# A change to a kernel

A Trainium2 kernel in Tile for eight cores. Each change is traced through the code before it is run; then its result is given, and at the end why.

## The inputs

From the reference program:

~~~python
D_MODEL = 2048
BATCH = 1
SEQ = 512
DEPTH = 2
N_EVEN = (DEPTH + 1) // 2
N_ODD = DEPTH // 2
W_A = D_MODEL // 2
W_B = D_MODEL // 2
HEAD_DIM = 64
CONV_A = 3
CONV_B = 31
W_C = D_MODEL
POOL_WINDOWS = (2, 4, 8, 16)
N_POOL_GROUPS = len(POOL_WINDOWS)
G_C = W_C // N_POOL_GROUPS
EVEN_IN = 4 * W_A + 3 * W_B
ODD_IN = 2 * W_C
EPS = 1e-6
kernel_name = "hybrid_shortconv_conformer_pool_sandwich"
_drawn_inputs = setup_float32
def setup_float32(seed: int = 0) -> dict:
    key = jax.random.key(0)
    ks = jax.random.split(key, 24)
    f32 = jnp.float32
    def nrm(k, shape, scale):
        return jax.random.normal(k, shape, f32) * scale
    def gain(k, shape):
        return 1.0 + 0.05 * jax.random.normal(k, shape, f32)
    return {
        "x": jax.random.normal(ks[0], (BATCH, SEQ, D_MODEL), f32),
        "e_norm_pre": gain(ks[1], (N_EVEN, D_MODEL)),
        "e_norm_post": gain(ks[2], (N_EVEN, D_MODEL)),
        "e_w_in": nrm(ks[3], (N_EVEN, D_MODEL, EVEN_IN), D_MODEL ** -0.5),
        "e_a_conv": nrm(ks[4], (N_EVEN, CONV_A, W_A), CONV_A ** -0.5),
        "e_b_conv": nrm(ks[5], (N_EVEN, CONV_B, W_B), CONV_B ** -0.5),
        "e_b_conv_bias": nrm(ks[6], (N_EVEN, W_B), 0.02),
        "e_b_ln_g": gain(ks[7], (N_EVEN, W_B)),
        "e_b_ln_b": nrm(ks[8], (N_EVEN, W_B), 0.02),
        "e_w_out": nrm(ks[9], (N_EVEN, W_A + W_B, D_MODEL), (W_A + W_B) ** -0.5),
        "o_norm_pre": gain(ks[10], (N_ODD, D_MODEL)),
        "o_norm_post": gain(ks[11], (N_ODD, D_MODEL)),
        "o_w_in": nrm(ks[12], (N_ODD, D_MODEL, ODD_IN), D_MODEL ** -0.5),
        "o_c_w": nrm(ks[13], (N_ODD, N_POOL_GROUPS, G_C, G_C), G_C ** -0.5),
        "o_c_b": nrm(ks[14], (N_ODD, N_POOL_GROUPS, G_C), 0.02),
        "o_c_scale": gain(ks[15], (N_ODD, W_C)),
        "o_w_out": nrm(ks[16], (N_ODD, W_C, D_MODEL), W_C ** -0.5),
    }
def setup_float32(seed=0):
    import zlib
    import numpy as np
    out = dict(_drawn_inputs(seed))
    spreads = {}
    factors = {'e_b_conv_bias': 3.101, 'e_b_ln_b': 6.75}
    for name, (base, spread) in spreads.items():
        noise = np.random.default_rng([zlib.crc32(name.encode()), seed]).standard_normal(out[name].shape)
        drawn = base * np.exp(spread * noise) if base else spread * noise
        out[name] = __import__('jax').numpy.asarray(drawn.astype(out[name].dtype))
    for name, factor in factors.items():
        out[name] = (out[name] * factor).astype(out[name].dtype)
    return out
def setup_inputs():
    return {k: jnp.asarray(v).astype(jnp.bfloat16) for k, v in setup_float32(0).items()}
~~~

## The kernel

This version passes the check below.

~~~python
import contextlib
import ml_dtypes
import numpy as np
from concourse import mybir
import concourse.bass as bass
from concourse.libnrt import PhysicalAddress
from concourse.replica_groups import get_dma_mask_from_physical, logical_to_physical_core_id
AF = mybir.ActivationFunctionType
ALU = mybir.AluOpType
AX = mybir.AxisListType
ALL = ("core_a", "core_b", "hbm")
EPS = 1e-6
D = 2048
WB = 1024
def input_shard_spec():
    return {
        "e_norm_post": (None, ALL),
        "e_a_conv": (None, None, ALL),
        "e_b_conv": (None, None, ALL),
        "e_b_conv_bias": (None, ALL),
        "e_b_ln_g": (None, ALL),
        "e_b_ln_b": (None, ALL),
        "e_w_out": (None, None, ALL),
        "o_norm_pre": (None, ALL),
        "o_norm_post": (None, ALL),
        "o_c_w": (None, ("core_a", "core_b"), None, "hbm"),
        "o_c_b": (None, ("core_a", "core_b"), "hbm"),
        "o_c_scale": (None, ALL),
        "o_w_out": (None, None, ALL),
    }
def pool_bands():
    i, o = np.arange(128)[:, None], np.arange(128)[None, :]
    out = np.zeros((4, 128, 3, 128), np.float32)
    for g in range(4):
        w = 2 << g
        inside = ((i <= o) & (o - i < w)).astype(np.float32)
        out[g, :, 0] = inside / w - (i == o)
        out[g, :, 1] = (o - (i - 128) < w).astype(np.float32) / w
        out[g, :, 2] = inside / np.minimum(o + 1, w) - (i == o)
    return out.astype(ml_dtypes.bfloat16)
def tap_masks():
    k = np.arange(32)[:, None]
    shift, step = k % 4 == np.arange(4)[None, :], k // 4 == np.arange(8)[None, :]
    return np.concatenate([shift, step], 1).astype(ml_dtypes.bfloat16)
def kernel(tc, ins, outs):
    nc = tc.nc
    bf = mybir.dt.bfloat16
    f32 = mybir.dt.float32
    i32 = mybir.dt.int32
    x, out = ins["x"], outs[0]
    PSUM = bass.MemoryType.PSUM
    ET = mybir.EngineType
    SYNC = mybir.DependencyInfo(mybir.DependencyClass.Sync, mybir.DependencyReason.DATA)
    def after(inst, other):
        tc.add_manual_dep(inst.ins, other.ins.name, SYNC, reason="pace")
    with (
        tc.tile_pool(name="sb", bufs=1) as P,
        tc.tile_pool(name="wk", bufs=2) as W,
        tc.tile_pool(name="pacc", bufs=4, space=PSUM) as PA,
        tc.tile_pool(name="ptr", bufs=2, space=PSUM) as PT,
        tc.tile_pool(name="pms", bufs=2, space=PSUM) as PM,
    ):
        xt = P.tile([128, 4, 256], bf, name="xt")
        hT = [P.tile([128, 8, 4, 64], bf, name=f"hT{i}") for i in range(4)]
        w0 = [P.tile([128, 16, 128], bf, name=f"w0_{b}") for b in range(7)]
        wo0 = P.tile([128, 16, 256], bf, name="wo0")
        w1 = [P.tile([128, 16, 256], bf, name=f"w1_{b}") for b in range(2)]
        cw = P.tile([128, 4, 256], bf, name="cw")
        wo1 = P.tile([128, 16, 256], bf, name="wo1")
        xo = P.tile([128, 4, 256], bf, name="xo")
        gp0 = P.tile([128, 256], bf, name="gp0")
        gp1 = P.tile([128, 256], bf, name="gp1")
        g0r = P.tile([16, 128], bf, name="g0r")
        prm = P.tile([16, 128], bf, name="prm")
        wr = P.tile([32, 128], bf, name="wr")
        tapm = P.tile([32, 12], bf, name="tapm")
        uA = [P.tile([128, 8, 256], bf, name=f"uA{h}") for h in range(2)]
        uB = [P.tile([128, 8, 256], bf, name=f"uB{h}") for h in range(2)]
        h1 = [P.tile([128, 8, 2, 128], bf, name=f"h1_{q}") for q in range(4)]
        pp = [P.tile([128, 2, 128], bf, name=f"pp{q}") for q in range(4)]
        band = P.tile([128, 3, 128], bf, name="band")
        u1 = [hT[q].rearrange("p r k t -> p (r k t)") for q in range(4)]
        u1 = [t.rearrange("p (r c t) -> p r c t", r=8, c=2) for t in u1]
        orx = [P.tile([128, 8, 256], bf, name=f"orx{q}") for q in range(4)]
        lnr = [P.tile([128, 8, 4], f32, name=f"lnr{h}") for h in range(2)]
        ysr = [P.tile([128, 8, 4], f32, name=f"ysr{q}") for q in range(4)]
        zsr = [P.tile([128, 8, 1], f32, name=f"zsr{q}") for q in range(4)]
        warm = P.tile([128, 1], f32, name="warm")
        nc.vector.memset(warm[:], 0.0)
        nc.vector.memset(wr[:], 0.0)
        nc.vector.memset(prm[:], 0.0)
        dma = nc.sync.dma_start
        nc.scalar.dma_start(out=g0r[:], in_=ins["e_norm_pre"][0].rearrange("(k p) -> k p", p=128))
        nc.scalar.dma_start(out=wr[0:31], in_=ins["e_b_conv"][0])
        pid = nc.partition_id()
        nc.scalar.activation(warm[:], warm[:], AF.Silu)
        xv = x[0].rearrange("(t p) d -> p t d", p=128)
        wv = ins["e_w_in"][0].rearrange("(k p) (b n) -> p k b n", p=128, b=7)
        AX_, AB_, AC_, AZ_, BV_, BG_, BZ_ = range(7)
        xr = x[0].rearrange("(h t) (k j c) -> h j t k c", h=2, j=2, k=4)
        for h in range(2):
            dma(out=xt[64 * h : 64 * h + 64], in_=xr[h][:, bass.ds(pid * 32, 32)])
        def load_w0(b, k0, k1):
            return dma(out=w0[b][:, k0:k1], in_=wv[:, k0:k1, b, bass.ds(pid * 128, 128)])
        load_w0(BG_, 0, 8)
        load_w0(BG_, 8, 16)
        load_w0(BV_, 0, 4)
        gated = [load_w0(BV_, k, k + 4) for k in (4, 8, 12)]
        paced = gated[1:]
        for b in (AX_, AC_, BZ_, AZ_, AB_):
            if b in (AX_, AC_):
                paced.append(load_w0(b, 0, 8))
                paced.append(load_w0(b, 8, 16))
            else:
                paced.append(load_w0(b, 0, 16))
        paced.append(dma(out=xo[:], in_=xv[:, :, bass.ds(pid * 256, 256)]))
        wo0v = ins["e_w_out"][0].rearrange("(k p) n -> p k n", p=128)
        w1v = ins["o_w_in"][0].rearrange("(k p) (b n) -> p k b n", p=128, b=2)
        wo1v = ins["o_w_out"][0].rearrange("(k p) n -> p k n", p=128)
        for k0 in (8, 0):
            paced.append(dma(out=wo0[:, k0 : k0 + 8], in_=wo0v[:, k0 : k0 + 8]))
        for b in range(2):
            for k0 in (0, 8):
                paced.append(
                    dma(out=w1[b][:, k0 : k0 + 8], in_=w1v[:, k0 : k0 + 8, b, bass.ds(pid * 256, 256)])
                )
        cwv = ins["o_c_w"][0, 0].rearrange("(j k p) n -> p j k n", p=128, j=2)
        for j in range(2):
            paced.append(dma(out=cw[:, 2 * j : 2 * j + 2], in_=cwv[:, bass.ds((pid + j) % 2, 1)]))
        bands = nc.inline_tensor(pool_bands(), name="pool_bands")
        paced.append(dma(out=band[:], in_=bands[bass.ds(pid // 2, 1)]))
        for k0 in (0, 8):
            paced.append(dma(out=wo1[:, k0 : k0 + 8], in_=wo1v[:, k0 : k0 + 8]))
        for i in range(2, len(paced)):
            after(paced[i], paced[i - 2])
        last_loads = paced[-2:]
        ident = P.tile([128, 128], bf, name="ident")
        ones = P.tile([128, 256], bf, name="ones")
        mhalf = P.tile([128, 2], f32, name="mhalf")
        nc.vector.memset(ones[:], 1.0)
        nc.vector.memset(mhalf[:], -0.5)
        nc.gpsimd.affine_select(
            out=ident[:], in_=ones[:, 0:128], pattern=[[-1, 128]], compare_op=ALU.is_equal,
            fill=0.0, base=0, channel_multiplier=1,
        )
        def pw(dst, src):
            nc.gpsimd.tensor_tensor(out=dst, in0=src, in1=mhalf[0 : src.shape[0], 0 : src.shape[1]], op=ALU.pow)
        g0c = P.tile([128, 16], f32, name="g0c")
        xg = P.tile([128, 4, 4, 64], bf, name="xg")
        hx = [P.tile([128, 4, 64], bf, name=f"hx{i}") for i in range(4)]
        pair = P.tile([128, 64], f32, name="pair")
        for h in range(2):
            nc.vector.tensor_tensor(
                out=pair[:, 32 * h : 32 * h + 32], in0=ident[:, 64 * h : 64 * h + 32],
                in1=ident[:, 64 * h + 32 : 64 * h + 64], op=ALU.add,
            )
        def xnorm():
            pp = PM.tile([128, 512], f32, name="pm")
            nc.tensor.matmul(pp[:, 0:16], lhsT=g0r[:], rhs=ident[0:16, 0:16], start=True, stop=True)
            nc.vector.tensor_copy(g0c[:], pp[:, 0:16])
            ss = P.tile([128, 2], f32, name="ss")
            junk = [P.tile([128, 2, 256], bf, name=f"junk{i}") for i in range(2)]
            nc.scalar.activation(junk[0][:], xt[:, 0:2], AF.Square, scale=D ** -0.5, accum_out=ss[:, 0:1])
            nc.vector.tensor_tensor_reduce(
                out=junk[1][:], in0=xt[:, 2:4], in1=xt[:, 2:4], op0=ALU.mult, op1=ALU.add,
                scale=1.0 / D, scalar=0.0, accum_out=ss[:, 1:2],
            )
            ps = [PT.tile([128, 8, 64], f32, name="pT").rearrange("p a b -> p (a b)") for _ in range(2)]
            def tp(i):
                for kk in range(2):
                    nc.tensor.matmul(
                        ps[i // 2][:, (2 * (i % 2) + kk) * 128 :][:, 0:128], lhsT=xt[:, i, kk * 128 : kk * 128 + 128],
                        rhs=ident[:], start=True, stop=True,
                    )
            tp(0)
            tp(1)
            nc.tensor.matmul(pp[0:64, 16:18], lhsT=pair[:], rhs=ss[:], start=True, stop=True)
            tp(2)
            tp(3)
            ms = P.tile([64, 1], f32, name="ms")
            nc.vector.tensor_scalar(
                out=ms[:], in0=pp[0:64, 16:17], scalar1=pp[0:64, 17:18], scalar2=EPS, op0=ALU.add, op1=ALU.add
            )
            r = P.tile([64, 1], f32, name="r0")
            pw(r[:], ms[:])
            dr = P.tile([64, 64], bf, name="dr")
            def gain(i):
                nc.vector.tensor_tensor(
                    out=xg[:, i].rearrange("p (j k) (h t) -> p k h j t", j=2, h=2),
                    in0=ps[i // 2][:, (i % 2) * 256 : (i % 2) * 256 + 256].rearrange("p (k h j t) -> p k h j t", k=2, h=2, j=2),
                    in1=g0c[:, 4 * i : 4 * i + 4].rearrange("p (j k) -> p k j", j=2).unsqueeze(2).unsqueeze(4).to_broadcast([128, 2, 2, 2, 32]),
                    op=ALU.mult,
                )
            def scale(i):
                last = nc.vector.tensor_tensor(
                    out=hx[i][:], in0=xg[:, i], in1=pp[:, 64:128].unsqueeze(1).to_broadcast([128, 4, 64]), op=ALU.mult
                )
                bcast(
                    hT[i].rearrange("p r k t -> p r (k t)"), hx[i].rearrange("p k t -> p (k t)"),
                    "R p f -> S p R f", hT[i][:],
                )
                if i:
                    after(gated[i - 1], last)
            gain(0)
            nc.vector.tensor_scalar(out=dr[:], in0=ident[0:64, 0:64], scalar1=r[:, 0:1], scalar2=None, op0=ALU.mult)
            nc.tensor.matmul(pp[:, 64:128], lhsT=ones[0:64, 0:128], rhs=dr[:], start=True, stop=True)
            gain(1)
            scale(0)
            scale(1)
            gain(2)
            scale(2)
            gain(3)
            scale(3)
        def warmup():
            wp = PA.tile([128, 512], f32, name="acc")
            for i in range(18):
                nc.tensor.matmul(wp[:, 0:256], lhsT=ident[:], rhs=ones[:], start=True, stop=True)
        rows, todo = {}, []
        def param_loads():
            nrow = 0
            load = nc.gpsimd.dma_start
            load(out=tapm[:], in_=nc.inline_tensor(tap_masks(), name="tap_masks")[:, :])
            for name, ap in (
                ("bbias", ins["e_b_conv_bias"][:, :]),
                ("aconv", ins["e_a_conv"][0]),
                ("lng", ins["e_b_ln_g"][:, :]),
                ("lnb", ins["e_b_ln_b"][:, :]),
                ("g1", ins["o_norm_pre"][0].rearrange("(k p) -> k p", p=128)),
                ("cb", ins["o_c_b"][0, 0].rearrange("(k p) -> k p", p=128)),
                ("cs", ins["o_c_scale"][0].rearrange("(k p) -> k p", p=128)),
            ):
                n = ap.shape[0]
                rows[name] = nrow
                todo.append((prm[nrow : nrow + n, :], ap))
                nrow += n
            for dst, ap in todo[:3]:
                load(out=dst, in_=ap)
        def late_param_loads():
            for dst, ap in todo[3:]:
                nc.gpsimd.dma_start(out=dst, in_=ap)
            nc.gpsimd.dma_start(out=gp0[:], in_=ins["e_norm_post"][0].partition_broadcast(128))
            nc.gpsimd.dma_start(out=gp1[:], in_=ins["o_norm_post"][0].partition_broadcast(128))
        pc = P.tile([128, 16], f32, name="pc")
        wcol = P.tile([128, 32], bf, name="wcol")
        sel = P.tile([128, 32], bf, name="sel")
        wst = P.tile([128, 32, 32], bf, name="wst")
        dgA = P.tile([128, 3, 128], bf, name="dgA")
        wm = P.tile([32, 4, 4, 32], bf, name="wm")
        def tap_rows():
            for c in range(4):
                nc.vector.tensor_tensor(
                    out=wm[:, c], in0=wr[:, 32 * c : 32 * c + 32].unsqueeze(1).to_broadcast([32, 4, 32]),
                    in1=tapm[:, 0:4].unsqueeze(2).to_broadcast([32, 4, 32]), op=ALU.mult,
                )
            for s in range(4):
                nc.vector.tensor_scalar(
                    out=sel[32 * s : 32 * s + 32], in0=ident[32 * s : 32 * s + 32, 32 * s : 32 * s + 32],
                    scalar1=0.5, scalar2=None, op0=ALU.mult,
                )
        def params():
            pp = PM.tile([128, 512], f32, name="pm")
            for c in range(4):
                nc.tensor.matmul(
                    pp[:, 8 * c : 8 * c + 8], lhsT=wm[:, c].rearrange("k s m -> k (s m)"), rhs=tapm[:, 4:12],
                    start=True, stop=True,
                )
            nc.tensor.matmul(pp[:, 32:48], lhsT=prm[:], rhs=ident[0:16, 0:16], start=True, stop=True)
            nc.vector.tensor_copy(wcol[:], pp[:, 0:32])
            nc.vector.tensor_copy(pc[:], pp[:, 32:48])
            nc.vector.tensor_tensor(
                out=wst[:], in0=sel[:].unsqueeze(1).to_broadcast([128, 32, 32]),
                in1=wcol[:].unsqueeze(2).to_broadcast([128, 32, 32]), op=ALU.mult,
            )
            for j in range(3):
                nc.vector.tensor_scalar(
                    out=dgA[:, j], in0=ident[:], scalar1=col("aconv", j), scalar2=None, op0=ALU.mult
                )
        def col(name, i=0):
            c = rows[name] + i
            return pc[:, c : c + 1]
        yst = [P.tile([128, 4], f32, name=f"yst{q}") for q in range(4)]
        def xstat():
            for q in range(4):
                jk = W.tile([128, 256], bf, name="jk")
                nc.scalar.activation(jk[:], xo[:, q], AF.Square, scale=D ** -0.5, accum_out=yst[q][:, 3:4])
        glu = P.tile([128, 30 + 512], bf, name="glu")
        acx = P.tile([128, 2 + 512], bf, name="acx")
        nc.vector.memset(glu[:, 0:30], 0.0)
        nc.vector.memset(acx[:, 0:2], 0.0)
        im = [P.tile([128, 4, 284], bf, name=f"im{h}") for h in range(2)]
        for t in im:
            nc.vector.memset(t[96:128, :, 280:284], 0.0)
        def im2col(h):
            for c in range(4):
                eng = nc.gpsimd if c == 3 else nc.vector
                for s in range(4):
                    n = 284 if s < 3 else 283
                    eng.tensor_copy(
                        im[h][32 * s : 32 * s + 32, c, 0:n],
                        glu[32 * c : 32 * c + 32, 256 * h + s : 256 * h + s + n],
                    )
        ths = {}
        def gat(h, pg):
            ths[h] = P.tile([128, 256], bf, name=f"th{h}")
            nc.scalar.activation(ths[h][:], pg[:, 0:256], AF.Tanh, scale=0.5)
        def val(h, pv):
            nc.vector.scalar_tensor_tensor(
                out=glu[:, 30 + 256 * h : 286 + 256 * h], in0=ths[h][:], scalar=1.0, in1=pv[:, 0:256],
                op0=ALU.add, op1=ALU.mult,
            )
        cbt = [P.tile([128, 256], bf, name=f"cb{h}") for h in range(2)]
        def convB(h):
            ps = PA.tile([128, 512], f32, name="acc")
            for j in range(8):
                for c in range(4):
                    nc.tensor.matmul(
                        ps[32 * c : 32 * c + 32, 0:256], lhsT=wst[:, 8 * c + j], rhs=im[h][:, c, 4 * j : 4 * j + 256],
                        start=(j == 0), stop=(j == 7), tile_position=(0, 32 * c),
                    )
            sq = P.tile([128, 256], bf, name="sq", bufs=2)
            nc.scalar.activation(cbt[h][:], ps[:, 0:256], AF.Identity, bias=col("bbias"))
            nc.scalar.activation(sq[:], ps[:, 0:256], AF.Square, bias=col("bbias"))
            return sq
        def lnstat(h, sq):
            pst = PM.tile([128, 512], f32, name="pm")
            for tt in range(2):
                sl = slice(tt * 128, tt * 128 + 128)
                nc.tensor.matmul(pst[:, tt : tt + 1], lhsT=cbt[h][:, sl], rhs=ones[:, 0:1], start=True, stop=True)
                nc.tensor.matmul(pst[:, 2 + tt : 3 + tt], lhsT=sq[:, sl], rhs=ones[:, 0:1], start=True, stop=True)
            st = P.tile([128, 4], f32, name=f"lst{h}")
            nc.vector.tensor_copy(st[:], pst[:, 0:4])
            bcast(lnr[h][:], st[:], "R p f -> S p R f", lnr[h][:])
        def sum8(dst, src):
            nc.vector.tensor_reduce(out=dst, in_=src.rearrange("p r f -> p f r"), axis=AX.X, op=ALU.add)
        def lnscal(h):
            sm = W.tile([128, 4], f32, name="lsm")
            sum8(sm[:], lnr[h][:])
            mu = W.tile([128, 2], f32, name="lmu")
            nc.vector.tensor_scalar(out=mu[:], in0=sm[:, 0:2], scalar1=1.0 / WB, scalar2=None, op0=ALU.mult)
            ex = W.tile([128, 2], f32, name="lex")
            nc.vector.tensor_scalar(
                out=ex[:], in0=sm[:, 2:4], scalar1=1.0 / WB, scalar2=EPS, op0=ALU.mult, op1=ALU.add
            )
            m2 = W.tile([128, 2], f32, name="lm2")
            nc.vector.tensor_tensor(out=m2[:], in0=mu[:], in1=mu[:], op=ALU.mult)
            var = W.tile([128, 2], f32, name="lvar")
            nc.vector.tensor_tensor(out=var[:], in0=ex[:], in1=m2[:], op=ALU.subtract)
            nc.vector.tensor_scalar(out=var[:], in0=var[:], scalar1=EPS, scalar2=None, op0=ALU.max)
            a = W.tile([128, 2], f32, name="la")
            pw(a[:], var[:])
            b = W.tile([128, 2], f32, name="lb")
            nc.vector.scalar_tensor_tensor(
                out=b[:], in0=mu[:], scalar=-1.0, in1=a[:], op0=ALU.mult, op1=ALU.mult
            )
            dg = P.tile([128, 2, 2, 128], bf, name="ldg", bufs=2)
            for tt in range(2):
                for i, s in enumerate((a, b)):
                    nc.vector.tensor_scalar(
                        out=dg[:, i, tt], in0=ident[:], scalar1=s[:, tt : tt + 1], scalar2=None, op0=ALU.mult
                    )
            return dg
        def lnapply(h, dg, sbz):
            pb = PM.tile([128, 512], f32, name="pm")
            for i in range(2):
                nc.tensor.matmul(
                    pb[:, i * 256 : i * 256 + 256], lhsT=ones[:, 0:128], rhs=dg[:, i].rearrange("p t f -> p (t f)"),
                    start=True, stop=True,
                )
            t1 = P.tile([128, 256], f32, name="lt1", bufs=2)
            nc.vector.tensor_tensor(out=t1[:], in0=cbt[h][:], in1=pb[:, 0:256], op=ALU.mult)
            nc.vector.tensor_tensor(out=t1[:], in0=t1[:], in1=pb[:, 256:512], op=ALU.add)
            sy = P.tile([128, 256], bf, name="lsy", bufs=2)
            nc.scalar.activation(sy[:], t1[:], AF.Silu, scale=col("lng"), bias=col("lnb"))
            ub = P.tile([128, 256], bf, name=f"ub{h}")
            nc.vector.tensor_tensor(out=ub[:], in0=sy[:], in1=sbz[:], op=ALU.mult)
            bcast(uB[h][:], ub[:], "R p f -> S p R f", uB[h][:])
        def mm0(h, b, ks=range(16), ps=None):
            if ps is None:
                ps = PA.tile([128, 512], f32, name="acc")
            for k in ks:
                nc.tensor.matmul(
                    ps[:, 0:256].rearrange("p (r t) -> p r t", r=8), lhsT=w0[b][:, k], rhs=hT[k // 4][:, :, k % 4, 32 * h : 32 * h + 32],
                    start=(k == 0), stop=(k == 15),
                )
            return ps
        def silu_of(ps, name):
            t = P.tile([128, 256], bf, name=name, bufs=2)
            nc.scalar.activation(t[:], ps[:, 0:256], AF.Silu)
            return t
        saz = {}
        axs = {}
        def ax(h, ps):
            axs[h] = P.tile([128, 256], bf, name="axs", bufs=2)
            nc.scalar.copy(axs[h][:], ps[:, 0:256])
        def ac(h):
            ps = mm0(h, AC_)
            nc.vector.tensor_tensor(
                out=acx[:, 2 + 256 * h : 258 + 256 * h], in0=ps[:, 0:256], in1=axs[h][:], op=ALU.mult
            )
        def az(h):
            saz[h] = silu_of(mm0(h, AZ_), "saz")
        czs = {}
        def aconv(h):
            pca = PA.tile([128, 512], f32, name="acc")
            for j in range(3):
                nc.tensor.matmul(
                    pca[:, 0:256], lhsT=dgA[:, j], rhs=acx[:, 256 * h + j : 256 * h + j + 256],
                    start=(j == 0), stop=(j == 2),
                )
            czs[h] = P.tile([128, 256], bf, name="cz", bufs=2)
            nc.vector.tensor_tensor(out=czs[h][:], in0=pca[:, 0:256], in1=saz[h][:], op=ALU.mult)
        def ab(h, ps):
            ua = P.tile([128, 256], bf, name=f"ua{h}")
            nc.vector.tensor_tensor(out=ua[:], in0=ps[:, 0:256], in1=czs[h][:], op=ALU.mult)
            bcast(uA[h][:], ua[:], "R p f -> S p R f", uA[h][:])
        def bz(h):
            return silu_of(mm0(h, BZ_), "sbz")
        ygt = {}
        lps = {}
        def l0mm(q, ks):
            h, tt = q // 2, q % 2
            if q not in lps:
                lps[q] = PA.tile([128, 512], f32, name="acc")
            for k in ks:
                src = uA[h][:, k] if k < 8 else uB[h][:, k - 8]
                nc.tensor.matmul(
                    lps[q][:, 0:256], lhsT=src[:, tt * 128 : tt * 128 + 128], rhs=wo0[:, k],
                    start=(k == 8), stop=(k == 7),
                )
        B_ROWS, A_ROWS = range(8, 16), range(8)
        def l0st1(q):
            ps = lps[q]
            yg = P.tile([128, 256], bf, name=f"yg{q}")
            ygt[q] = yg
            nc.vector.tensor_tensor(out=yg[:], in0=ps[:, 0:256], in1=gp0[:], op=ALU.mult)
            jk = W.tile([128, 256], bf, name="jk")
            nc.scalar.activation(jk[:], ps[:, 0:256], AF.Square, scale=D ** -0.5, accum_out=yst[q][:, 0:1])
        def l0st2(q):
            st, yg = yst[q], ygt[q]
            jk2 = W.tile([128, 256], bf, name="jk2")
            nc.vector.tensor_tensor_reduce(
                out=jk2[:], in0=yg[:], in1=xo[:, q], op0=ALU.mult, op1=ALU.add,
                scale=2.0 / D, scalar=0.0, accum_out=st[:, 1:2],
            )
            jk3 = W.tile([128, 256], bf, name="jk3")
            nc.scalar.activation(jk3[:], yg[:], AF.Square, scale=D ** -0.5, accum_out=st[:, 2:3])
            bcast(ysr[q][:], st[:], "R p f -> S p R f", ysr[q][:])
        x1 = [P.tile([128, 256], f32, name=f"x1_{q}") for q in range(4)]
        vn = [P.tile([128, 256], bf, name=f"vn{q}") for q in range(4)]
        r1s, sms, r2s, es = {}, {}, {}, {}
        def h1a(q):
            sm = sms[q] = P.tile([128, 4], f32, name=f"ysm{q}")
            sum8(sm[:], ysr[q][:])
            ms = W.tile([128, 1], f32, name="yms")
            nc.vector.tensor_scalar(out=ms[:], in0=sm[:, 0:1], scalar1=EPS, scalar2=None, op0=ALU.add)
            r1s[q] = P.tile([128, 1], f32, name=f"yr1_{q}")
            pw(r1s[q][:], ms[:])
            rec = W.tile([128, 1], f32, name="yrec")
            nc.vector.reciprocal(rec[:], ms[:])
            e = es[q] = P.tile([128, 1], f32, name=f"ye{q}")
            nc.vector.scalar_tensor_tensor(
                out=e[:], in0=sm[:, 2:3], scalar=rec[:, 0:1], in1=sm[:, 3:4], op0=ALU.mult, op1=ALU.add
            )
        def h1b(q):
            b = W.tile([128, 1], f32, name="yb")
            nc.vector.scalar_tensor_tensor(
                out=b[:], in0=sms[q][:, 1:2], scalar=r1s[q][:, 0:1], in1=es[q][:], op0=ALU.mult, op1=ALU.add
            )
            nc.vector.tensor_scalar(out=b[:], in0=b[:], scalar1=0.0, scalar2=EPS, op0=ALU.max, op1=ALU.add)
            r2s[q] = P.tile([128, 1], f32, name=f"yr2_{q}")
            pw(r2s[q][:], b[:])
        hps, dgs = {}, {}
        def h1g(q):
            dg = dgs[q] = W.tile([128, 2, 128], bf, name="ydg")
            nc.vector.tensor_scalar(
                out=dg[:, 0], in0=ident[:], scalar1=r2s[q][:, 0:1], scalar2=None, op0=ALU.mult
            )
            nc.vector.tensor_scalar(
                out=dg[:, 1], in0=ident[:], scalar1=r1s[q][:, 0:1], scalar2=r2s[q][:, 0:1],
                op0=ALU.mult, op1=ALU.mult,
            )
        def h1m(q):
            yg, dg = ygt[q], dgs[q]
            hps[q] = [PT.tile([128, 8, 64], f32, name="pT").rearrange("p a b -> p (a b)") for _ in range(2)]
            for c in range(2):
                o = hps[q][c][:, 0:128]
                cs = slice(c * 128, c * 128 + 128)
                nc.tensor.matmul(o, lhsT=xo[:, q, cs], rhs=dg[:, 0], start=True, stop=False)
                nc.tensor.matmul(o, lhsT=yg[:, cs], rhs=dg[:, 1], start=False, stop=True)
        def h1d(q):
            h, qq = q // 2, q % 2
            ps = hps[q]
            hs = P.tile([128, 2, 128], bf, name=f"hs{q}")
            nc.scalar.mul(hs[:, 0], ps[0][:, 0:128], col("g1", 0))
            nc.vector.tensor_scalar(out=hs[:, 1], in0=ps[1][:, 0:128], scalar1=col("g1", 1), scalar2=None, op0=ALU.mult)
            bcast(h1[q][:], hs[:], "R p c f -> S p R c f", h1[q][:])
        def h1e(q):
            nc.vector.scalar_tensor_tensor(
                out=x1[q][:], in0=ygt[q][:], scalar=r1s[q][:, 0:1], in1=xo[:, q], op0=ALU.mult, op1=ALU.add
            )
        def vmm(q):
            ps = PA.tile([128, 512], f32, name="acc")
            for k in range(16):
                nc.tensor.matmul(
                    ps[:, 0:256], lhsT=h1[q][:, k // 2, k % 2], rhs=w1[0][:, k], start=(k == 0), stop=(k == 15)
                )
            i = nc.scalar.copy(vn[q][:], ps[:, 0:256])
            if q == 1:
                after(last_loads[0], i)
        pds = {}
        def p2p(dst_of, src, s, target_of, engines=(ET.Pool,)):
            for arm in tc.SwitchCoreId(list(engines), n=128):
                r = arm.logical % 8
                n = 0
                if target_of(r) != r:
                    phys = logical_to_physical_core_id(arm.logical - r + target_of(r))
                    pa = PhysicalAddress.from_phys(phys)
                    mask = get_dma_mask_from_physical(arm.pa.phys, phys)
                    cc.remote_dma(
                        dst_of(r), src, remote_sem=s, pid=pa.pnc, routing_id=pa.rid, dma_engine_mask=mask,
                        local_sem=psent,
                    )
                    n = mask.bit_count()
                yield r, n
        def pool(q):
            ps = PM.tile([128, 512], f32, name="pm")
            for c in range(2):
                o = ps[:, c * 128 : c * 128 + 128]
                cs = slice(c * 128, c * 128 + 128)
                nc.tensor.matmul(o, lhsT=vn[q][:, cs], rhs=band[:, 2 if q == 0 else 0], start=True, stop=(q == 0))
                if q:
                    nc.tensor.matmul(o, lhsT=vn[q - 1][:, cs], rhs=band[:, 1], start=False, stop=True)
            pd = pds[q] = P.tile([128, 2, 128], bf, name=f"pd{q}")
            nc.vector.tensor_copy(pd[:].rearrange("p c f -> p (c f)"), ps[:, 0:256])
            s = sem()
            for r, n in p2p(lambda r: pp[q][:], pd[:], s, lambda r: r ^ 1):
                cc.wait_inc(s, n, acquire=[pp[q][:]])
        zst = {}
        zps = {}
        def zmm(q, c):
            if c == 0:
                zst[q] = P.tile([128, 2, 128], bf, name=f"zs{q}")
                zps[q] = PA.tile([128, 512], f32, name="acc")
            ps, zs = zps[q], zst[q]
            for k in range(16):
                nc.tensor.matmul(
                    ps[:, c * 128 : c * 128 + 128], lhsT=w1[1][:, k, c * 128 : c * 128 + 128],
                    rhs=h1[q][:, k // 2, k % 2], start=(k == 0), stop=(k == 15),
                )
            if c == 1:
                nc.scalar.activation(zs[:].rearrange("p c f -> p (c f)"), ps[:, 0:256], AF.Silu)
                for i in range(2):
                    nc.scalar.mul(zs[:, i], zs[:, i], col("cs", i))
        def gmm(q):
            us = P.tile([128, 2, 128], bf, name=f"us{q}")
            ps = PM.tile([128, 512], f32, name="pm")
            for c in range(2):
                o = ps[:, c * 128 : c * 128 + 128]
                for k in range(4):
                    src = pds[q] if k < 2 else pp[q]
                    nc.tensor.matmul(
                        o, lhsT=cw[:, k, c * 128 : c * 128 + 128], rhs=src[:, k % 2],
                        start=(k == 0), stop=(k == 3),
                    )
            for c in range(2):
                nc.vector.scalar_tensor_tensor(
                    out=us[:, c], in0=ps[:, c * 128 : c * 128 + 128], scalar=col("cb", c), in1=zst[q][:, c],
                    op0=ALU.add, op1=ALU.mult,
                )
            bcast(u1[q][:], us[:], "R p c f -> S p R c f", u1[q][:])
        y1g = {}
        def l1out(q):
            ps = PA.tile([128, 512], f32, name="acc")
            st = P.tile([128, 1], f32, name=f"zst{q}")
            yg = y1g[q] = P.tile([128, 256], f32, name=f"y1g{q}")
            for k in range(16):
                nc.tensor.matmul(
                    ps[:, 0:256], lhsT=u1[q][:, k // 2, k % 2], rhs=wo1[:, k], start=(k == 0), stop=(k == 15)
                )
            jk = W.tile([128, 256], bf, name="jk")
            nc.scalar.activation(jk[:], ps[:, 0:256], AF.Square, scale=D ** -0.5, accum_out=st[:, 0:1])
            nc.vector.tensor_tensor(out=yg[:], in0=ps[:, 0:256], in1=gp1[:], op=ALU.mult)
            bcast(zsr[q][:], st[:], "R p f -> S p R f", zsr[q][:])
        def l1fin(q):
            sm = W.tile([128, 1], f32, name="zsm")
            sum8(sm[:], zsr[q][:])
            nc.vector.tensor_scalar(out=sm[:], in0=sm[:], scalar1=EPS, scalar2=None, op0=ALU.add)
            r = W.tile([128, 1], f32, name="zr")
            pw(r[:], sm[:])
            o = orx[q][:, 0]
            nc.vector.scalar_tensor_tensor(
                out=o, in0=y1g[q][:], scalar=r[:, 0:1], in1=x1[q][:], op0=ALU.mult, op1=ALU.add
            )
            s = sem()
            for rank, n in p2p(lambda r: orx[q][:, r], o, s, lambda r: 0, (ET.Pool, ET.SP)):
                assert n == (0 if rank == 0 else 16 if rank < 4 else 8)
                if rank == 0:
                    cc.wait_inc(s, 3 * 16 + 4 * 8, acquire=[orx[q][:]])
                    dma(out=out[0, q * 128 : q * 128 + 128, :].rearrange("p (r f) -> p r f", r=8), in_=orx[q][:])
                if q == 3:
                    cc.wait_inc(
                        psent, 4 * 16 + 4 * n, acquire_for_writing=[t[:] for t in pds.values()], block_collective=True
                    )
        S = []
        with tc.collective(
            replica_groups=[list(range(8))],
            shared_outs=[t[:] for g in (hT, uA, uB, h1, pp, orx, lnr, ysr, zsr) for t in g],
            sems=36,
        ) as cc:
            pool_sems = list(cc.sems)
            def sem():
                S.append(pool_sems[len(S)])
                return S[-1]
            sent = sem()
            psent = sem()
            sources = []
            def bcast(dst, src, pattern, whole):
                s = sem()
                cc.remote_dma_broadcast_einops(dst, src, remote_sem=s, repeat=pattern, local_sem=sent)
                sources.append(src)
                cc.wait_inc(s, 16, acquire=[whole])
            with tc.manual_schedule(engines={ET.PE, ET.DVE, ET.Activation, ET.Pool}):
                param_loads()
                xnorm()
                late_param_loads()
                tap_rows()
                warmup()
                g, v = [None, None], [None, None]
                for i in range(4):
                    ks = range(4 * i, 4 * i + 4)
                    for h in range(2):
                        g[h] = mm0(h, BG_, ks, g[h])
                    for h in range(2):
                        v[h] = mm0(h, BV_, ks, v[h])
                for h in range(2):
                    gat(h, g[h])
                for h in range(2):
                    val(h, v[h])
                    im2col(h)
                g = [None, None]
                for ks in (range(8), range(8, 16)):
                    for h in range(2):
                        g[h] = mm0(h, AX_, ks, g[h])
                for h in range(2):
                    ax(h, g[h])
                params()
                sq0 = convB(0)
                ac(0)
                lnstat(0, sq0)
                ac(1)
                sq1 = convB(1)
                ps = mm0(0, BZ_)
                dg0 = lnscal(0)
                sbz0 = silu_of(ps, "sbz")
                lnstat(1, sq1)
                lnapply(0, dg0, sbz0)
                az(0)
                xstat()
                dg1 = lnscal(1)
                aconv(0)
                ab(0, mm0(0, AB_))
                sbz1 = bz(1)
                lnapply(1, dg1, sbz1)
                az(1)
                aconv(1)
                l0mm(0, B_ROWS)
                l0mm(0, A_ROWS)
                l0st1(0)
                l0st2(0)
                ab(1, mm0(1, AB_))
                h1a(0)
                h1b(0)
                l0mm(1, B_ROWS)
                l0mm(1, A_ROWS)
                l0st1(1)
                l0st2(1)
                l0mm(2, B_ROWS)
                h1g(0)
                h1m(0)
                h1d(0)
                l0mm(3, B_ROWS)
                l0mm(2, A_ROWS)
                h1a(1)
                h1b(1)
                l0st1(2)
                l0st2(2)
                l0mm(3, A_ROWS)
                h1g(1)
                h1m(1)
                h1d(1)
                l0st1(3)
                l0st2(3)
                vmm(0)
                h1e(0)
                h1a(2)
                h1b(2)
                zmm(0, 0)
                h1g(2)
                h1a(3)
                zmm(0, 1)
                h1m(2)
                h1d(2)
                h1b(3)
                h1g(3)
                pool(0)
                vmm(1)
                h1m(3)
                h1d(3)
                h1e(1)
                zmm(1, 0)
                pool(1)
                zmm(1, 1)
                gmm(0)
                h1e(2)
                h1e(3)
                vmm(2)
                gmm(1)
                vmm(3)
                pool(2)
                l1out(0)
                pool(3)
                zmm(2, 0)
                zmm(2, 1)
                l1fin(0)
                gmm(2)
                zmm(3, 0)
                zmm(3, 1)
                gmm(3)
                l1out(1)
                l1out(2)
                l1fin(1)
                l1out(3)
                l1fin(2)
                l1fin(3)
            cc.wait_inc(
                sent, len(sources) * nc.gpsimd.remote_dma_broadcast_local_sem_inc,
                acquire_for_writing=sources, block_collective=True,
            )
~~~

## The check

Each version is built for the chip and then run in the instruction-level simulator with its race detector on. The run must end, and the outputs must be finite and agree with the reference within bounds. A version can fail by a data race, a semaphore race, a deadlock, NaN or inf, wrong values, a read of memory that it has not written, or a refusal by the build. The simulator fills memory that was never written with NaN and refuses most reads of bytes that still belong to an earlier tile. Tile gives a tile its slot at its first write; tiles of one tag take their slots in the order in which the code first writes them, while other ready work may be reordered; a deadlock over slots is found when the kernel is built.

## Change 1, to the kernel above

~~~diff
--- before.py
+++ after.py
@@ -14,6 +14,7 @@
 WB = 1024
 def input_shard_spec():
     return {
+        "x": (None, ALL, None),
         "e_norm_post": (None, ALL),
         "e_a_conv": (None, None, ALL),
         "e_b_conv": (None, None, ALL),
@@ -71,7 +72,8 @@
         gp0 = P.tile([128, 256], bf, name="gp0")
         gp1 = P.tile([128, 256], bf, name="gp1")
         g0r = P.tile([16, 128], bf, name="g0r")
-        prm = P.tile([16, 128], bf, name="prm")
+        prm = P.tile([8, 128], bf, name="prm")
+        prl = P.tile([8, 128], bf, name="prl")
         wr = P.tile([32, 128], bf, name="wr")
         tapm = P.tile([32, 12], bf, name="tapm")
         uA = [P.tile([128, 8, 256], bf, name=f"uA{h}") for h in range(2)]
@@ -89,22 +91,26 @@
         nc.vector.memset(warm[:], 0.0)
         nc.vector.memset(wr[:], 0.0)
         nc.vector.memset(prm[:], 0.0)
+        nc.vector.memset(prl[:], 0.0)
         dma = nc.sync.dma_start
+        dma(
+            out=xt[:].rearrange("(j t) k c -> j t k c", j=2),
+            in_=x[0].rearrange("t (k j c) -> j t k c", j=2, k=4),
+        )
+        pid = nc.partition_id()
         nc.scalar.dma_start(out=g0r[:], in_=ins["e_norm_pre"][0].rearrange("(k p) -> k p", p=128))
         nc.scalar.dma_start(out=wr[0:31], in_=ins["e_b_conv"][0])
-        pid = nc.partition_id()
         nc.scalar.activation(warm[:], warm[:], AF.Silu)
-        xv = x[0].rearrange("(t p) d -> p t d", p=128)
         wv = ins["e_w_in"][0].rearrange("(k p) (b n) -> p k b n", p=128, b=7)
         AX_, AB_, AC_, AZ_, BV_, BG_, BZ_ = range(7)
-        xr = x[0].rearrange("(h t) (k j c) -> h j t k c", h=2, j=2, k=4)
-        for h in range(2):
-            dma(out=xt[64 * h : 64 * h + 64], in_=xr[h][:, bass.ds(pid * 32, 32)])
         def load_w0(b, k0, k1):
             return dma(out=w0[b][:, k0:k1], in_=wv[:, k0:k1, b, bass.ds(pid * 128, 128)])
         load_w0(BG_, 0, 8)
         load_w0(BG_, 8, 16)
         load_w0(BV_, 0, 4)
+        xsend = nc.dram_tensor("xsend", (64, 2048), bf).ap()
+        xrecv = nc.dram_tensor("xrecv", (512, 256), bf).ap()
+        dma(out=xsend, in_=x[0])
         gated = [load_w0(BV_, k, k + 4) for k in (4, 8, 12)]
         paced = gated[1:]
         for b in (AX_, AC_, BZ_, AZ_, AB_):
@@ -113,7 +119,6 @@
                 paced.append(load_w0(b, 8, 16))
             else:
                 paced.append(load_w0(b, 0, 16))
-        paced.append(dma(out=xo[:], in_=xv[:, :, bass.ds(pid * 256, 256)]))
         wo0v = ins["e_w_out"][0].rearrange("(k p) n -> p k n", p=128)
         w1v = ins["o_w_in"][0].rearrange("(k p) (b n) -> p k b n", p=128, b=2)
         wo1v = ins["o_w_out"][0].rearrange("(k p) n -> p k n", p=128)
@@ -149,11 +154,7 @@
         xg = P.tile([128, 4, 4, 64], bf, name="xg")
         hx = [P.tile([128, 4, 64], bf, name=f"hx{i}") for i in range(4)]
         pair = P.tile([128, 64], f32, name="pair")
-        for h in range(2):
-            nc.vector.tensor_tensor(
-                out=pair[:, 32 * h : 32 * h + 32], in0=ident[:, 64 * h : 64 * h + 32],
-                in1=ident[:, 64 * h + 32 : 64 * h + 64], op=ALU.add,
-            )
+        nc.vector.tensor_tensor(out=pair[:], in0=ident[:, 0:64], in1=ident[:, 64:128], op=ALU.add)
         def xnorm():
             pp = PM.tile([128, 512], f32, name="pm")
             nc.tensor.matmul(pp[:, 0:16], lhsT=g0r[:], rhs=ident[0:16, 0:16], start=True, stop=True)
@@ -186,9 +187,9 @@
             dr = P.tile([64, 64], bf, name="dr")
             def gain(i):
                 nc.vector.tensor_tensor(
-                    out=xg[:, i].rearrange("p (j k) (h t) -> p k h j t", j=2, h=2),
-                    in0=ps[i // 2][:, (i % 2) * 256 : (i % 2) * 256 + 256].rearrange("p (k h j t) -> p k h j t", k=2, h=2, j=2),
-                    in1=g0c[:, 4 * i : 4 * i + 4].rearrange("p (j k) -> p k j", j=2).unsqueeze(2).unsqueeze(4).to_broadcast([128, 2, 2, 2, 32]),
+                    out=xg[:, i].rearrange("p (j k) t -> p k j t", j=2),
+                    in0=ps[i // 2][:, (i % 2) * 256 : (i % 2) * 256 + 256].rearrange("p (k j t) -> p k j t", k=2, j=2),
+                    in1=g0c[:, 4 * i : 4 * i + 4].rearrange("p (j k) -> p k j", j=2).unsqueeze(3).to_broadcast([128, 2, 2, 64]),
                     op=ALU.mult,
                 )
             def scale(i):
@@ -211,9 +212,11 @@
             scale(2)
             gain(3)
             scale(3)
+            bcast(xrecv, xsend, "R t (S c) -> S (R t) c", xrecv, "rearrange")
+            dma(out=xo[:], in_=xrecv.rearrange("(q p) c -> p q c", p=128))
         def warmup():
             wp = PA.tile([128, 512], f32, name="acc")
-            for i in range(18):
+            for i in range(15):
                 nc.tensor.matmul(wp[:, 0:256], lhsT=ident[:], rhs=ones[:], start=True, stop=True)
         rows, todo = {}, []
         def param_loads():
@@ -231,7 +234,8 @@
             ):
                 n = ap.shape[0]
                 rows[name] = nrow
-                todo.append((prm[nrow : nrow + n, :], ap))
+                dst = prm if nrow < 5 else prl
+                todo.append((dst[nrow % 5 if nrow < 5 else nrow - 5 :][0:n, :], ap))
                 nrow += n
             for dst, ap in todo[:3]:
                 load(out=dst, in_=ap)
@@ -240,7 +244,8 @@
                 nc.gpsimd.dma_start(out=dst, in_=ap)
             nc.gpsimd.dma_start(out=gp0[:], in_=ins["e_norm_post"][0].partition_broadcast(128))
             nc.gpsimd.dma_start(out=gp1[:], in_=ins["o_norm_post"][0].partition_broadcast(128))
-        pc = P.tile([128, 16], f32, name="pc")
+        pc = P.tile([128, 8], f32, name="pc")
+        pcl = P.tile([128, 8], f32, name="pcl")
         wcol = P.tile([128, 32], bf, name="wcol")
         sel = P.tile([128, 32], bf, name="sel")
         wst = P.tile([128, 32, 32], bf, name="wst")
@@ -264,9 +269,9 @@
                     pp[:, 8 * c : 8 * c + 8], lhsT=wm[:, c].rearrange("k s m -> k (s m)"), rhs=tapm[:, 4:12],
                     start=True, stop=True,
                 )
-            nc.tensor.matmul(pp[:, 32:48], lhsT=prm[:], rhs=ident[0:16, 0:16], start=True, stop=True)
+            nc.tensor.matmul(pp[:, 32:40], lhsT=prm[:], rhs=ident[0:8, 0:8], start=True, stop=True)
             nc.vector.tensor_copy(wcol[:], pp[:, 0:32])
-            nc.vector.tensor_copy(pc[:], pp[:, 32:48])
+            nc.vector.tensor_copy(pc[:], pp[:, 32:40])
             nc.vector.tensor_tensor(
                 out=wst[:], in0=sel[:].unsqueeze(1).to_broadcast([128, 32, 32]),
                 in1=wcol[:].unsqueeze(2).to_broadcast([128, 32, 32]), op=ALU.mult,
@@ -275,9 +280,13 @@
                 nc.vector.tensor_scalar(
                     out=dgA[:, j], in0=ident[:], scalar1=col("aconv", j), scalar2=None, op0=ALU.mult
                 )
+        def late_params():
+            pp = PM.tile([128, 512], f32, name="pm")
+            nc.tensor.matmul(pp[:, 0:8], lhsT=prl[:], rhs=ident[0:8, 0:8], start=True, stop=True)
+            nc.vector.tensor_copy(pcl[:], pp[:, 0:8])
         def col(name, i=0):
             c = rows[name] + i
-            return pc[:, c : c + 1]
+            return pc[:, c : c + 1] if c < 5 else pcl[:, c - 5 : c - 4]
         yst = [P.tile([128, 4], f32, name=f"yst{q}") for q in range(4)]
         def xstat():
             for q in range(4):
@@ -379,7 +388,7 @@
                 ps = PA.tile([128, 512], f32, name="acc")
             for k in ks:
                 nc.tensor.matmul(
-                    ps[:, 0:256].rearrange("p (r t) -> p r t", r=8), lhsT=w0[b][:, k], rhs=hT[k // 4][:, :, k % 4, 32 * h : 32 * h + 32],
+                    ps[:, 0:256].rearrange("p (r t) -> p r t", r=4), lhsT=w0[b][:, k], rhs=hT[k // 4][:, 4 * h : 4 * h + 4, k % 4],
                     start=(k == 0), stop=(k == 15),
                 )
             return ps
@@ -604,8 +613,9 @@
         S = []
         with tc.collective(
             replica_groups=[list(range(8))],
-            shared_outs=[t[:] for g in (hT, uA, uB, h1, pp, orx, lnr, ysr, zsr) for t in g],
-            sems=36,
+            shared_outs=[t[:] for g in (hT, uA, uB, h1, pp, orx, lnr, ysr, zsr) for t in g]
+            + [xrecv],
+            sems=37,
         ) as cc:
             pool_sems = list(cc.sems)
             def sem():
@@ -614,9 +624,9 @@
             sent = sem()
             psent = sem()
             sources = []
-            def bcast(dst, src, pattern, whole):
+            def bcast(dst, src, pattern, whole, form="repeat"):
                 s = sem()
-                cc.remote_dma_broadcast_einops(dst, src, remote_sem=s, repeat=pattern, local_sem=sent)
+                cc.remote_dma_broadcast_einops(dst, src, remote_sem=s, local_sem=sent, **{form: pattern})
                 sources.append(src)
                 cc.wait_inc(s, 16, acquire=[whole])
             with tc.manual_schedule(engines={ET.PE, ET.DVE, ET.Activation, ET.Pool}):
@@ -630,6 +640,8 @@
                     ks = range(4 * i, 4 * i + 4)
                     for h in range(2):
                         g[h] = mm0(h, BG_, ks, g[h])
+                    if i == 1:
+                        params()
                     for h in range(2):
                         v[h] = mm0(h, BV_, ks, v[h])
                 for h in range(2):
@@ -643,12 +655,12 @@
                         g[h] = mm0(h, AX_, ks, g[h])
                 for h in range(2):
                     ax(h, g[h])
-                params()
                 sq0 = convB(0)
                 ac(0)
                 lnstat(0, sq0)
                 ac(1)
                 sq1 = convB(1)
+                late_params()
                 ps = mm0(0, BZ_)
                 dg0 = lnscal(0)
                 sbz0 = silu_of(ps, "sbz")
~~~

### Trace

1. The hunks in order.
- Spec: `x` is cut into eight along the sequence, so `x[0]` is [64, 2048] per core.
- `prm` becomes 8 rows; `prl` (8 rows) is added with its memset.
- The `xt` load becomes one DMA; `pid` moves; `xv` and `xr` go.
- DRAM `xsend` and `xrecv` are new, with a DMA into `xsend`. `xo` leaves the paced list.
- `pair` and `gain` take new views.
- A broadcast into `xrecv` and a DMA into `xo` follow `scale(3)`. Warmup drops from 18 to 15.
- `todo`, `pc`, `pcl`, `params`, `late_params` and `col` are split.
- `mm0` has a new rhs view.
- `shared_outs` gains `xrecv`; `sems` goes from 36 to 37; `bcast` gets `form`.
- `params()` moves to i == 1; `late_params()` runs after `convB(1)`.

2. Does the new `xt` hold what `xnorm` expects? The source `x[0].rearrange("t (k j c) -> j t k c", j=2, k=4)` has shape [2, 64, 4, 256]. Partition 64j+t, block k, column c takes token t, feature 512k+256j+c. Partition 0 holds token 0, j=0; partition 70 holds token 6, j=1; partition 127 holds token 63, j=1. All 128 partitions are filled.

3. Is the destination view legal? `xt[:].rearrange("(j t) k c -> j t k c", j=2)` has dim 0 stepping 64 partitions and dim 1 stepping one. The Trainium skill warns that a DMA on an SBUF view whose non-leading dim steps partitions mis-addresses on the chip, because the partition comes from dim 0 alone. Here the two dims sit in natural order: 2 steps of 64 rows over 64 steps of one row equal one dim of 128 rows. A builder that folds adjacent dims emits the plain [128, 1024] pattern. Whether this one folds, or the simulator indexes flatly, is not printed. In a flat reading the bytes are right too. This stays an open risk, without a printed line that makes it fail.

4. Statistics. `pair` is `ident[:, 0:64] + ident[:, 64:128]`, so row 64j+t has its one at column t. `pp[0:64, 16:18]` sums the j halves per token; adding columns 16 and 17 joins k 0:2 and k 2:4. Both inputs start at partition 0, so the two-input quadrant rule is met. The result is 64 mean squares, matching `ms` of [64, 1].

5. `gain`. The matmul against `ident` puts feature kk*128+p of block i in the partitions and (j t) in 128 columns. `"p (k j t) -> p k j t"` with k=2, j=2 gives t=64. The output is `xg[:, i]` as (j k) t, so slot 2j+kk is feature chunk 4i+2j+kk, which `g0c[:, 4*i : 4*i + 4]` viewed as k j matches. For i=0, j=1, kk=0: features 256 to 383, chunk 2, slot 2. For i=3, j=1, kk=1: chunk 15. `unsqueeze(3)` gives [128, 2, 2, 1], broadcast to 64. There is one PSUM tensor input. The shapes agree.

6. `mm0`. `hT[i]` is [128, 8, 4, 64], with r the sender and now tokens 64r to 64r+63. For h=0, `4*h : 4*h + 4` takes r 0 to 3, tokens 0 to 255; for h=1, r 4 to 7, tokens 256 to 511. The output view r=4 gives [128, 4, 64]. Column 64r+t is the natural token within the half, which `glu`, `acx` and `l0mm` use. It closes.

7. `xo`. Pattern `"R t (S c) -> S (R t) c"` on eight [64, 2048] sources gives receiver S a [512, 256] block; row 64R+t is the global token. `xrecv.rearrange("(q p) c -> p q c", p=128)` yields q=4, as `xo` needs. Sender 7, t=63 lands at row 511, hence q=3, p=127. The feature slice is S*256, the columns the old `xv[:, :, bass.ds(pid * 256, 256)]` took.

8. Who orders `xsend` and `xrecv`? `dma(out=xsend, in_=x[0])` writes all 64 rows. The broadcast reads `xsend` later in program order, and Tile records RAW through access history. These are raw DRAM tensors rather than pool tiles, and the tracking of them is not printed. `xrecv` is in `shared_outs` and acquired by `cc.wait_inc(s, 16, acquire=[whole])` before the `xo` DMA. `sources.append(src)` covers `xsend` in the final `sent` wait. The count of 16 for the rearrange form is set inside the builder's call, which is not printed.

9. Semaphores. Broadcasts: 4 hT, 2 lnr, 2 uB, 2 uA, 4 ysr, 4 h1, 4 u1 and 4 zsr make 26. Four `pool` and four `l1fin` make 34; with `sent` and `psent` 36. The new broadcast makes 37, equal to `sems=37`. The final wait uses `len(sources)`, which grows by one by itself.

10. Could the SP queue jam? `after(last_loads[0], i)` holds a wo1 load until `vmm(1)`, which needs h1 and so `xo`, whose DMA is traced after that load. SP is not among the manual engines, so the scheduler may place ready work first, and the added edge forces the wo1 load after the `vmm(1)` copy. That copy depends on `xo`, so any order honouring the edges emits `xo` before wo1. Across cores, the `xo` DMA waits for eight broadcasts, each needing its own `xsend` load and standing on Pool behind the `hT` broadcasts, which need `scale`; none of these needs the wo1 load. No cycle forms.

11. Paced chain: removing `xo` shifts the indices only; each load still follows the one two earlier, and `paced[-2:]` are still the wo1 halves.

12. Parameter rows. bbias is at 0, aconv at 1 to 3, lng at 4, lnb at 5, g1 at 6 and 7, cb at 8 and 9, cs at 10 and 11. The first three go to `prm` at 0, 1, 4 (`nrow % 5`); the others to `prl` at 0, 1, 3, 5, ending at row 6 of 8. `todo[:3]` is exactly the `prm` group, so early `params()` needs no late load. `col("lnb")` reads `pcl[:, 0:1]`; `col("cs", 1)` reads `pcl[:, 6:7]`. Both memsets precede the DMAs, so the unused rows are zero and the matmul meets no NaN.

13. Early `params()`. `wm` and `sel` are written in `tap_rows()`, `tapm` and `prm` by `param_loads()`, both earlier. The DVE order is xnorm, tap_rows, params, val; nothing in `params` needs `val`. First reader `convB(0)` comes later. `late_params()` writes `pcl` before `lnapply(0)`, its first reader.

14. Tag "pm", two slots: xnorm A, params B, lnstat(0) A, late_params B, lnstat(1) A, lnapply(0) B. xnorm's tile is freed by `scale(3)`, before lnstat in DVE order; params by its copies; lnstat(0) by its `st` copy, earlier on DVE than the `pcl` copy. late_params waits for the `prl` loads, which stand on Pool behind the `hT` broadcasts and so behind `scale(3)`, and behind the `xrecv` broadcast, but wait on none of the later ones. "acc" is first written in the old order: wp, g0, g1, v0, v1. `params` adds nothing there, and its bank differs from the open accumulation groups.

15. Weighing. Layout, indices, semaphore count, slots and queue order all close. What is left rests on unprinted builder behaviour: the split partition view of step 3, and the DRAM tensors of step 8. The riskiest new access is the `xo` read of `xrecv`, closed by `cc.wait_inc(s, 16, acquire=[whole])`. The forecast is a pass; were it to fail, the split view or an untracked `xsend` would be met first.

Verdict before the run: it passes the check (chance of passing: 73 in 100).

### Result

The version read memory that it had not written, or went out of bounds.

~~~text
concourse.bass_interp.WorkerFailure: Worker process crashed during simulation: 1 (exit code 1), 2 (exit code 1), 3 (exit code 1), 4 (exit code 1), 5 (exit code 1), 7 (exit code 1), 8 (exit code 1)
Worker 1 raised ValueError: xt_109: access pattern [[65536, 2], [256, 256], [1, 256]] at element offset 0, with 2-byte elements, spans bytes [0, 131072) of each partition, counted from the tensor's first byte there, but the tensor's bytes there are [0, 2048). On trn2 a run past the end does not wrap into the next partition: it lands on whatever is allocated after the tensor in the same one. Keep the access inside the tensor, or allocate one tensor that covers the whole range
(The other workers' errors are in this exception's `raised`, and on stderr.)
~~~

## Trying a fix

Step 3 left this open. `[65536, 2]` is its 64-partition step (64 × 1024 elements), and `[256, 256]` folds t with k, not j with t. `xt` needs its own 128-partition dim 0; `out=xt[:]` supplies it and keeps one DMA.

~~~diff
--- before.py
+++ after.py
@@ -95,5 +95,5 @@
         dma = nc.sync.dma_start
         dma(
-            out=xt[:].rearrange("(j t) k c -> j t k c", j=2),
+            out=xt[:],
             in_=x[0].rearrange("t (k j c) -> j t k c", j=2, k=4),
         )
~~~

The destination becomes 128 rows of 1024 elements, in the same order as the source's (j t) k c. The passing kernel paired a plain 64-row slice of `xt` with a [2, 32, 4, 256] source, so unequal ranks of equal size were accepted there. No count or space total changes. The main risk is a fault hidden until now: the broadcast between the DRAM tensors `xsend` and `xrecv`, or its ordering and acquire. Chance of passing: 77 in 100.

The patched version passed the check.

The run confirms the fault at the `xt` load and its cure: with partitions in dim 0 the rest of the change passes, in the simulator only, not on a chip. It keeps the single DMA and gives up nothing of the change. That `xt` needs "its own 128-partition dim 0" holds for one DMA; the kernel before the change wrote two 64-partition slices. The new lines around `xsend` and `xrecv` passed only together with the rest.

## Why change 1 failed

The Trainium skill's DMA page gives the rule that decides the case: on the SBUF side the partition comes from dim 0 only, and later steps run on inside that partition's row. Before the change the kernel wrote slices `xt[64 * h : 64 * h + 64]` and split only the DRAM side, so every partition stood in dim 0.

On a chip the load would go wrong too (not run): the same page reports, measured on trn2, that such data lands in unrelated SBUF bytes.

The trace in hindsight. Step 3 reached the right line and cited the right rule, then left it as "an open risk, without a printed line that makes it fail". It supposed that a builder might fold `j` and `t` into one dim of 128 rows, and that "In a flat reading the bytes are right too". Nothing printed showed such a fold. The flat reading is exactly what the cited page denies. Step 2's "All 128 partitions are filled" does not hold for this view, whose dim 0 has a count of 2. Step 15 said that layout closes and called the `xo` read of `xrecv` the riskiest new access; it named the split view as one of two faults that would be met first, yet still forecast a pass.

Step 15 also named an untracked `xsend` as a second possible fault. The patched version keeps those lines, and its run shows no fault there. Step 8's count of 16 is settled: eight senders add 2 each. The recount in step 9 (26 + 8 + 2 + 1 = 37) holds.

To carry over. When a DMA takes an SBUF tile whose partition axis is rearranged into two dims, write out each dim's step and count on both sides. If the SBUF side steps partitions in any dim after dim 0, do not count on the build to fold it into dim 0: here `t` was folded with `k` instead, and the transfer ran past the tile's row. Leave the tile's partitions in dim 0 and split only the DRAM side.
